# A change to a kernel

A Trainium2 kernel in raw Bass for eight cores. Each change is traced through the code before it is run; then its result is given, and at the end why.

## The inputs

From the reference program:

~~~python
D_MODEL = 1024
BATCH = 4
SEQ = 8192
DEPTH = 1
CHUNK = 64
MIX_WIDTH = D_MODEL
CONV_WIDTH = MIX_WIDTH // 2
CONV_GROUPS = 8
CONV_K = 3
GMLP_WIDTH = MIX_WIDTH - CONV_WIDTH
GMLP_HEADS = 8
GMLP_HEAD_DIM = GMLP_WIDTH // GMLP_HEADS
GMLP_BLOCK = 128
D_FF = 4 * D_MODEL
IN_PROJ = 3 * CONV_WIDTH + 2 * GMLP_WIDTH
EPS = 1e-6
kernel_name = "hybrid_conv_gmlp_parallel_block"
def setup_inputs(seed: int = 0) -> dict:
    key = jax.random.key(seed)
    ks = jax.random.split(key, 16)
    f32 = jnp.float32
    nrm = lambda k, shape, scale: (jax.random.normal(k, shape, f32) * scale)
    return {
        "x": jax.random.normal(ks[0], (BATCH, SEQ, D_MODEL), f32),
        "norm1_g": 1.0 + nrm(ks[1], (DEPTH, D_MODEL), 0.02),
        "w_in": nrm(ks[2], (DEPTH, D_MODEL, IN_PROJ), D_MODEL ** -0.5),
        "conv_w": nrm(ks[3], (DEPTH, CONV_WIDTH, CONV_K), CONV_K ** -0.5),
        "gmlp_ln_g": 1.0 + nrm(ks[4], (DEPTH, GMLP_WIDTH), 0.02),
        "gmlp_ln_b": nrm(ks[5], (DEPTH, GMLP_WIDTH), 0.02),
        "gmlp_ws": nrm(ks[6], (DEPTH, GMLP_HEADS, GMLP_BLOCK, GMLP_BLOCK), GMLP_BLOCK ** -0.5),
        "gmlp_bs": 1.0 + nrm(ks[7], (DEPTH, GMLP_HEADS, GMLP_BLOCK), 0.02),
        "out_norm_conv_g": 1.0 + nrm(ks[8], (DEPTH, CONV_WIDTH), 0.02),
        "out_norm_gmlp_g": 1.0 + nrm(ks[9], (DEPTH, GMLP_WIDTH), 0.02),
        "w_out": nrm(ks[10], (DEPTH, MIX_WIDTH, D_MODEL), MIX_WIDTH ** -0.5),
        "norm2_g": 1.0 + nrm(ks[11], (DEPTH, D_MODEL), 0.02),
        "w_up": nrm(ks[12], (DEPTH, D_MODEL, D_FF), D_MODEL ** -0.5),
        "w_down": nrm(ks[13], (DEPTH, D_FF, D_MODEL), D_FF ** -0.5),
        "final_g": 1.0 + nrm(ks[14], (D_MODEL,), 0.02),
    }
~~~

## The kernel

This version passes the check below. Parts that the changes do not touch are left out, as marked.

~~~python
import contextlib
import random
import numpy as np
import concourse.bass as bass
import concourse.mybir as mybir
from concourse.bass_utils import run_bass_kernel_spmd
F32 = mybir.dt.float32
BF16 = mybir.dt.bfloat16
F16 = mybir.dt.float16
ALU = mybir.AluOpType
AF = mybir.ActivationFunctionType
NCORES = 8
D = 1024
SEQ = 8192
BATCH = 4
TOK = SEQ * BATCH // NCORES
MT = 512
NMT = TOK // MT
NGRP = NMT // 2
EPS = 1e-6
NPRM = 52
HW = 32
KB = 1024
PG = 512
TH = 256
ENGS = ("pe", "act", "dve", "pool", "sp")
DMA_FIRST, DMA_LAT = 2.3, {"sp": 2.0, "act": 2.0, "pool": 3.5}
# ... lines 28 to 33 left out
    def __init__(self, log):
        self.ops, self.left, self.phys = [], 0, None
        self.full, self.seeded = True, False
        log.append(self)
    def __getitem__(self, ix):
        return Late(self, lambda t: t[ix])
    def keys(self):
        return [("ps", id(self))]
class Late:
    def __init__(self, bank, fn):
        self.bank, self.fn = bank, fn
    def rearrange(self, *a, **k):
        return Late(self.bank, lambda t: self.fn(t).rearrange(*a, **k))
    def ap(self):
        return self.fn(self.bank.phys)
def real(x):
    return x.ap() if isinstance(x, Late) else x
class Queues:
    def __init__(self, rate=310e3):
        self.rate, self.t, self.work = rate, DMA_FIRST, {"sp": [], "pool": []}
# ... lines 54 to 68 left out
    def issue(self, eng, t, nbytes, weight):
        if t > self.t:
            self.drain(self.work, t)
            self.t = t
        self.work[eng].append([float(nbytes), weight])
        return self.drain({q: [list(x) for x in w] for q, w in self.work.items()}, 1e9)[eng] + DMA_LAT[eng]
class Sched:
    def __init__(self):
        self.ops = []
        self.last_w = {}
        self.readers = {}
    def add(self, eng, fn, reads=(), writes=(), occ=0.1, dur=None, dma_key=None, nbytes=0, key=None, banks=(), margin=0.0,
            packet=1.0):
        op = Op()
        op.margin, op.packet = margin, packet
# ... lines 84 to 94 left out
        op.deps, op.needs_inc, op.sem, op.semval, op.waits = [], False, None, None, []
# ... lines 96 to 174 left out
    def push(self, order, est, lat=0.12, dma_rate=290e3):
# ... lines 176 to 186 left out
        def dur(o):
            return o.dur if o.dma_key is None else o.occ + o.nbytes / dma_rate + DMA_LAT[o.eng] + 2 * o.margin
        while True:
            best = None
            for e in ENGS:
                if not ready[e]:
                    continue
                horizon = min(t_free[e], max(o.late - dur(o) + o.occ for o in ready[e]))
                o = max((o for o in ready[e] if o.late - dur(o) + o.occ >= horizon), key=lambda o: (o.start, o.idx))
                if best is None or (horizon, o.idx) > best[0]:
                    best = ((horizon, o.idx), o)
# ... lines 198 to 201 left out
            if o.dma_key is not None:
                dma_free = min(dma_free, o.late - DMA_LAT[o.eng] - 2 * o.margin) - o.nbytes / dma_rate
                end = min(end, dma_free)
            t_free[o.eng] = end - o.occ
            if not o.fixed:
                o.key = t_free[o.eng]
            for d in o.deps:
                d.late = min(d.late, t_free[o.eng] - lat)
                left[d] -= 1
                if not left[d]:
                    ready[d.eng].append(d)
    def place(self, ops, phys, lat=0.12):
        free = [[t, 0.0, [], False] for t in phys]
        for op in ops:
            op.succs = []
            op.npred = len(op.deps)
            op.ready_t = 0.0
        for op in ops:
# ... lines 220 to 231 left out
        while True:
            best = None
            for e in ENGS:
                lst = ready[e]
                if not lst:
                    continue
                soon = min((f[1] for f in free), default=1e9)
                soon_full = min((f[1] for f in free if f[3]), default=1e9)
                def ready_at(o):
                    if o.opens is None:
                        return o.ready_t
                    if len(free) <= reserve and o.idx > unopened[max(0, min(len(free), len(unopened)) - 1)]:
                        return 1e9
                    return max(o.ready_t, soon_full if o.opens.seeded else soon)
                horizon = max(t_free[e], min(ready_at(o) for o in lst))
                if horizon >= 1e9:
                    continue
                op = min((o for o in lst if ready_at(o) <= horizon), key=lambda o: (o.key, o.idx))
                if best is None or (horizon, op.idx) < best[0]:
                    best = ((horizon, op.idx), op)
# ... lines 252 to 255 left out
            if op.opens is not None:
                f = min((f for f in free if f[3] or not op.opens.seeded), key=lambda f: (max(f[1], st), f[3], f[1]))
                free.remove(f)
                op.opens.phys = f[0]
# ... lines 260 to 270 left out
            if op.dma_key is not None:
                op.finish = queues.issue(op.eng, st + op.occ, op.nbytes, op.packet) + op.margin
            else:
                op.finish = st + op.dur - op.occ + occ
            order.append(op)
            for b in op.banks:
                b.left -= 1
                if b.left == 0:
                    last = [o for o in b.ops if o.eng != "pe"] + [o for o in b.ops if o.eng == "pe"][-1:]
                    free.append([b.phys, max(o.finish for o in b.ops) + lat, last, b.full])
            for sc in op.succs:
                sc.npred -= 1
                sc.ready_t = max(sc.ready_t, op.finish + lat)
                if sc.npred == 0:
                    ready[sc.eng].append(sc)
        return order
    def resolve(self):
        keys = []
        for op in self.ops:
            op.waits = [d for d in op.deps if not (d.eng == "pe" and op.eng == "pe")]
            for d in op.waits:
                d.needs_inc = True
            if op.dma_key is not None:
                op.needs_inc = True
                if op.dma_key not in keys:
                    keys.append(op.dma_key)
        return keys
    def assign(self, eng_sems, dma_sems):
        cnt = {e: 0 for e in ENGS}
        dcnt = {}
        for op in self.ops:
            if op.dma_key is not None:
                dcnt[op.dma_key] = dcnt.get(op.dma_key, 0) + 16
                op.sem, op.semval = dma_sems[op.dma_key], dcnt[op.dma_key]
            elif op.needs_inc:
                cnt[op.eng] += 1
                op.sem, op.semval = eng_sems[op.eng], cnt[op.eng]
        self.final_dma = dict(dcnt)
# ... lines 309 to 326 left out
class Arena:
    def __init__(self, nc, base):
        self.nc, self.base = nc, base
    def buf(self, name, off, shape, dt):
        esz = 4 if dt == F32 else 2
        n = int(np.prod(shape))
        t = self.nc.alloc_sbuf_tensor_at(name, [128] + list(shape), dt, offset=self.base + off)
        return Buf(t, off, n * esz // (shape[0] if len(shape) > 1 else 1))
class Buf:
    def __init__(self, t, off, stride):
        self.t, self.off, self.stride = t, off, stride
    def __getitem__(self, ix):
        return self.t[ix]
    def keys(self, i=0, n=1):
        a = self.off + i * self.stride
        b = self.off + (i + n) * self.stride
        return [("sb", p) for p in range(a // PG, (b + PG - 1) // PG)]
    def cols(self, i, n, lo, hi):
        return [("sb", p) for j in range(i, i + n) for p in
                range((self.off + j * self.stride + lo) // PG, (self.off + j * self.stride + hi + PG - 1) // PG)]
def build_program():
    nc = bass.Bass("TRN2", target_bir_lowering=False)
    S = Sched()
    def din(name, shape):
        return nc.dram_tensor(name, shape, F32, kind="ExternalInput").ap()
    xT = din("xT", [NMT, 128, 8 * MT])
    xq = din("xq", [NMT, 128, 4, 4 * TH])
    xh = din("xh", [128, 8, HW])
    prm_d = din("prm", [128, NPRM])
    bsf_d = din("bsf", [128, 4, 128])
    wst_d = din("wst", [128, 8, 128])
    win_d = din("win", [5, 2, 128, 2048])
    wo_d = din("wo", [2, 128, 4 * 1024])
    wup_d = din("wup", [16, 128, 2048])
    wdn_d = din("wdn", [16, 128, 2048])
    oT = nc.dram_tensor("oT", [NMT, 128, 8 * MT], F32, kind="ExternalOutput").ap()
    x1_d = nc.dram_tensor("x1_s", [NMT, 128, 8 * MT], F32, kind="Internal").ap()
    es = contextlib.ExitStack()
    with es:
        base = (nc.sbuf_base + 1023) // 1024 * 1024
        ar = Arena(nc, base)
        PS = [es.enter_context(nc.psum_tensor(f"PS{i}", [128, MT], F32)) for i in range(8)]
        PRM = ar.buf("PRM", 0, [NPRM], F32)
        ONESD = ar.buf("ONESD", 256, [128], BF16)
        ONESE = ar.buf("ONESE", 512, [128], BF16)
        ONE1 = ar.buf("ONE1", 768, [64], F16)
        SMALL = ar.buf("SMALL", 1 * KB, [64], F32)
        IDN = ar.buf("IDN", 1280, [2, 128], F16)
        BIAS = ar.buf("BIAS", 2 * KB, [4, 128], F32)
        WST = ar.buf("WST", 4 * KB, [8, 128], F16)
        BIASK = BIAS.keys(0, 4)
        EPST = SMALL[:, 0:1]
        LNS, LNR, WMEAN, MSV = SMALL[:, 4:8], SMALL[:, 8:12], SMALL[:, 16:24], SMALL[:, 24:28]
        EPS2T = SMALL[:, 1:2]
        o = 6
        WV, WC, WX, WU, WB = [ar.buf(f"WIN{i}", (o + 14 * i) * KB, [7, 4, TH], F16) for i in range(5)]
        WIN = [WV, WU, WC, WX, WB]
        HD = ar.buf("HD", (o + 70) * KB, [4, 4, TH], F16)
        HR = [ar.buf("HR0", (o + 152) * KB, [4, 4, TH], F16), ar.buf("HR1", (o + 78) * KB, [4, 4, TH], F16)]
        WO = ar.buf("WO", (o + 86) * KB, [7, 4, MT], F16)
        YN = ar.buf("YN", (o + 114) * KB, [7, 4, TH], F16)
        Z = ar.buf("Z", (o + 128) * KB, [4, 640], F32)
        YA = ar.buf("YA", (o + 138) * KB, [4, MT], F32)
        VH = ar.buf("VH", (o + 146) * KB, [4, MT], F16)
        RSX = ar.buf("RSX", (o + 150) * KB, [MT], F32)
        V = ar.buf("V", (o + 160) * KB, [4, MT], F32)
        XQ = ar.buf("XQ", (o + 160) * KB, [4, 4, TH], BF16)
        YB = ar.buf("YB", (o + 168) * KB, [4, MT], F32)
        OB = [ar.buf(f"OB{i}", (o + 176 + 8 * i) * KB, [4, MT], F32) for i in range(2)]
        T = ar.buf("T", (o + 192) * KB, [4, TH], F32)
        DUMP = [ar.buf(f"DUMP{i}", (o + 192 + i) * KB, [MT], BF16) for i in range(2)]
        SQ = ar.buf("SQ", (o + 192) * KB, [4, MT], BF16)
        RSY = ar.buf("RSY", (o + 196) * KB, [MT], F32)
        MSB = [ar.buf(f"MSB{i}", (o + 198 + i) * KB, [MT], BF16) for i in range(2)]
        H2 = ar.buf("H2", o * KB, [7, 4, MT], F16)
        RING = [ar.buf(f"RING{i}", (o + 28 + 7 * i) * KB, [7, 4, 128], F16) for i in range(6)]
        A2 = ar.buf("A2", (o + 70) * KB, [8, 7, MT], BF16)
        SN = [ar.buf(f"SN{i}", (o + 132 + 6 * i) * KB, [3, MT], F32) for i in range(3)]
        SN4 = ar.buf("SN4", (o + 150) * KB, [MT], F32)
        RS2 = [ar.buf(f"RS2{i}", (o + 126 + 2 * i) * KB, [MT], F32) for i in range(3)]
        XS = [ar.buf(f"XS{i}", (o + 152 + 4 * i) * KB, [2, MT], F32) for i in range(2)]
        FSQ = [ar.buf(f"FSQ{i}", (o + a) * KB, [2, MT], BF16) for i, a in enumerate((160, 162, 152, 154))]
        RSL = [ar.buf(f"RSL{i}", (o + 164 + 2 * i) * KB, [MT], F32) for i in range(2)]
        EM = [ar.buf(f"EM{i}", (2 + i) * KB, [MT], BF16) for i in range(4)]
        R = [ar.buf("RA", (o + 168) * KB, [8, MT], F32), ar.buf("RB", (o + 184) * KB, [8, MT], F32)]
        assert base + (o + 200) * KB <= nc.sbuf_top
        XH = YB[:, 0, 0:8 * HW].rearrange("p (k j) -> p k j", k=8)
        RSH = YB[:, 1, 0:HW]
        CH = YB[:, 2, 0:4 * HW].rearrange("p (c j) -> p c j", c=4)
        ZH = YB[:, 3, 0:4 * HW].rearrange("p (c j) -> p c j", c=4)
        HQ = [ar.buf("HQ0", (o + 138) * KB, [8, HW], BF16), ar.buf("HQ1", (o + 139) * KB, [8, HW], F16)]
        SQH, HH = HQ[0][:, :, :], HQ[1][:, :, :]
        WSB = [ar.buf(f"WSB{i}", (o + 176 + 2 * i) * KB, [MT], F32) for i in range(3)]
        BSF = WSB[2][:, :].rearrange("p (c i) -> p c i", c=4)
        WSF = [WSB[i][:, :].rearrange("p (h i) -> p h i", h=4) for i in range(2)]
        G1, G2, GF, GCONV, GGM, GLN, BLN, CW = 0, 8, 16, 24, 28, 32, 36, 40
        CONST, ONES = [("const",)], [("const0",)]
        def pcol(b, k):
            return PRM[:, b + k:b + k + 1]
        rot = {}
        def nxt(name, n):
            v = rot.get(name, 0)
            rot[name] = (v + 1) % n
            return v
        banks = []
        def bank8(full=True):
            b = Bank(banks)
            b.full = full
            return b
        def pe(bank, mms, reads):
            def fn(e):
                ins = None
                for (o_, l, r, st, sp) in mms:
                    ins = e.matmul(real(o_), lhsT=l, rhs=r, start=st, stop=sp, skip_group_check=True)
                return ins
            occ = sum(max(r.shape[-1], 64) for (_o, _l, r, _s, _p) in mms) / 2370.0
            S.add("pe", fn, reads=reads, writes=bank.keys(), occ=occ, dur=occ + 0.2, banks=[bank])
        def act(out, in_, func, reads, writes, n=MT, **kw):
            aps = sum(1 for v in kw.values() if not isinstance(v, (int, float)))
            S.add("act", lambda e: e.activation(out=real(out), in_=real(in_), func=func, **kw), reads=reads,
                  writes=writes, occ=(n / 1.2 + 100 + 70 * aps) / 1000, dur=(n / 1.2 + 290 + 70 * aps) / 1000,
                  banks=[v.bank for v in (in_, out) if isinstance(v, Late)])
        def fork(src, dst):
            dst.seeded = True
            act(dst[:, :], src[:, :], AF.Identity, src.keys(), dst.keys())
        def dve(fn, reads, writes, n=MT, rate=1, src=None):
            S.add("dve", fn, reads=reads, writes=writes, occ=(n / rate + 90) / 960,
                  dur=(n / rate + 237) / 960, banks=[src.bank] if isinstance(src, Late) else [])
        def tt(out, in0, in1, op, reads, writes, n=MT, rate=1):
            dve(lambda e: e.tensor_tensor(out=out, in0=real(in0), in1=in1, op=op), reads, writes, n, rate, in0)
        def stt(out, in0, scalar, in1, op0, op1, reads, writes, n=MT):
            dve(lambda e: e.scalar_tensor_tensor(out=out, in0=real(in0), scalar=scalar, in1=in1, op0=op0, op1=op1),
                reads, writes, n + 53, 1, in0)
        def scale(ap, col, keys, n):
            dve(lambda e: e.tensor_scalar(out=ap, in0=ap, scalar1=col, scalar2=None, op0=ALU.mult), keys + CONST,
                keys, n, 4)
        def dma(eng, out, in_, reads, writes, dkey, nbytes, key=None, margin=0.5, packet=1.0, **kw):
            S.add(eng, lambda e: e.dma_start(out=out, in_=in_, **kw), reads=reads, writes=writes, dma_key=dkey,
                  nbytes=nbytes, occ=0.6 if eng == "sp" else 1.0, key=key, margin=margin, packet=packet)
        def rstd(out_ap, bank, n, writes, power=-0.5, eps=EPST):
            act(out_ap, bank[:, 0:n], AF.Ln, bank.keys() + ONES, writes, n=n, bias=eps, scale=1.0)
            act(out_ap, out_ap, AF.Exp, writes, writes, n=n, scale=power)
        def halve(q, n):
            h = n // 2
            tt(q[:, 0:h, :], q[:, 0:h, :], q[:, h:n, :], ALU.add, q.keys(0, n), q.keys(0, h), n=h * MT, rate=2)
        def stats(src, q, ones, extra):
            bank = bank8()
            for j in (0, 2):
                act(q[:, j:j + 2, :], src[:, j:j + 2, :], AF.Square, src.keys(j, 2), q.keys(j, 2), n=2 * MT)
            halve(q, 4)
            pe(bank, [(bank[:, :], ones[:, :], v, j == 0, j == 2) for j, v in enumerate((q[:, 0, :], q[:, 1, :], extra[:, :]))],
               q.keys(0, 2) + extra.keys() + ONES)
            return bank
        def first(n=[-1000]):
            n[0] += 1
            return n[0]
        def load_x(m, chain=None, n=2):
            for j in range(0, 4, n):
                after = [] if chain is None else chain[-3]
                landed = [("landed", "x", m, j)]
                dma("pool", HR[m % 2][:, j:j + n, :, :], xq[m, :, j:j + n, :].rearrange("p q (k t) -> p q k t", k=4),
                    after, HR[m % 2].keys(j, n) + landed, ("xl", m % 2, j), 4 * 128 * 1024 * n,
                    key=first() if m < 2 else None, margin=0.5 if m < 2 else 2.0, packet=1.7)
                if chain is not None:
                    chain.append(landed)
        QUAD = ((3, 2), (4, 1))
        def h_sums(m):
            v = HR[m % 2]
            tt(HD[:, 0:2, :, :], v[:, 0:2, :, :], v[:, 1:3, :, :], ALU.subtract, v.keys(0, 3), HD.keys(0, 2), n=8 * TH,
               rate=2)
            tt(HD[:, 2, :, :], HD[:, 1, :, :], v[:, 0, :, :], ALU.subtract, HD.keys(1) + v.keys(0), HD.keys(2), n=4 * TH,
               rate=2)
            tt(HD[:, 3, :, :], v[:, 3, :, :], HD[:, 2, :, :], ALU.add, HD.keys(2) + v.keys(3), HD.keys(3), n=4 * TH,
               rate=2)
        def form(m, b):
            h, i = (HD, (0, 2, 5, 6).index(b)) if b in (0, 2, 5, 6) else (HR[m % 2], b - 1)
            return h[:, i, :, :], h.keys(i)
        def x_stats(m):
# ... lines 505 to 513 left out
            pe(bt, [(bt[:, t:t + 1], XQ[:, 2 - 2 * (t // 2), j, 128 * (t % 2):128 * (t % 2) + 128], ONESD[:, 0:1],
                     t == 0 and j == 0, j == 1) for t in range(4) for j in range(2)], k + ONES)
            act(MSV, bt[:, 0:4], AF.Identity, bt.keys(), [("msv",)], n=4, scale=512.0 * EPS)
            act(msb[:, :], bank[:, :], AF.Identity, bank.keys(), msb.keys(), scale=4.0 * EPS)
            rstd(RSX[:, :], bank, MT, RSX.keys(), -1.0)
        def halo():
            act(SQH, XH, AF.Square, YB.keys(0), HQ[0].keys(), n=256)
            bank = bank8(False)
            pe(bank, [(bank[:, 0:HW], ONESD[:, :], SQH[:, k, :], k == 0, k == 7) for k in range(8)],
               HQ[0].keys() + ONES)
            rstd(RSH, bank, HW, YB.keys(1))
            tt(HH, XH, RSH.unsqueeze(1).broadcast_to([128, 8, HW]), ALU.mult, YB.keys(0, 2), HQ[1].keys(), n=8 * HW)
        WQ = ((0, 3), (1, 2))
        def halo_part(w, read):
            bank = bank8(False)
            pe(bank, [(bank[:, HW * c:HW * (c + 1)], w[:, WQ[k // 4][c // 2], k % 4, 128 * (c % 2):128 * (c % 2) + 128],
                       HH[:, k, :], k == 0, k == 7) for c in range(4) for k in range(8)], HQ[1].keys() + w.keys(0, 4))
            read(bank[:, 0:4 * HW].rearrange("p (c j) -> p c j", c=4), bank)
        def halo_c():
            halo_part(WC, lambda v, b: act(CH, v, AF.Identity, b.keys(), YB.keys(2), n=4 * HW))
        def halo_x():
            halo_part(WX, lambda v, b: tt(ZH, v, CH, ALU.mult, b.keys() + YB.keys(2), YB.keys(3), n=4 * HW))
            dve(lambda e: e.tensor_copy(out=Z[:, :, 126:128], in_=ZH[:, :, HW - 2:HW]), YB.keys(3),
                [k for c in range(4) for k in Z.cols(c, 1, 504, 512)], n=8)
        def quad(b, i, h, off=0):
            lo = off + TH * h
            return b[:, 2 * i:2 * i + 2, lo:lo + TH], b.cols(2 * i, 2, 4 * lo, 4 * (lo + TH))
        def two(bank):
            return bank[:, :].rearrange("p (u t) -> p u t", u=2)
        def copy(dst, bank):
            act(dst[0], two(bank), AF.Identity, bank.keys(), dst[1])
        def plus(dst, bank):
            tt(dst[0], two(bank), dst[0], ALU.add, bank.keys() + dst[1], dst[1])
        def times(dst, bank):
            tt(dst[0], two(bank), dst[0], ALU.mult, bank.keys() + dst[1], dst[1])
        def unit(prod, q11, q21, q12, q22):
            bA, bC, bD = bank8(), bank8(), bank8()
            prod(bA, P1, True, False)
            fork(bA, bD)
            prod(bD, P2, False, True)
            q11(bD)
            prod(bC, P5, True, False)
            copy(q22, bC)
            prod(bA, P6, False, False)
            copy(q12, bA)
            prod(bC, P3, False, True)
            plus(q12, bC)
            prod(bA, P7, False, False)
            plus(q22, bA)
            prod(bA, P4, False, True)
            q21(bA)
        def tprod(m, w):
            def prod(bank, p, first, last):
                a, b = p
                h, hk = form(m, b)
                pe(bank, [(bank[:, TH * u:TH * (u + 1)], w[:, a, k, 128 * u:128 * (u + 1)], h[:, k, :],
                           first and u == 0 and k == 0, last and k == 3) for u in range(2) for k in range(4)],
                   hk + w.keys(a))
            return prod
        def plain(w, evac):
            for oc in range(4):
                bank = bank8()
                for kk in range(2):
                    for h in range(2):
                        q, i = WQ[kk][oc // 2], QUAD[kk][h] - 1
                        pe(bank, [(bank[:, TH * h:TH * (h + 1)], w[:, q, k, 128 * (oc % 2):128 * (oc % 2) + 128],
                                   HR[0][:, i, k, :], kk == 0 and h == 0 and k == 0, kk == 1 and k == 3) for k in range(4)],
                           HR[0].keys(i) + w.keys(q))
                evac(oc, bank)
        def plain_v():
            for t in range(4):
                bank = bank8()
                for kk in range(2):
                    i, u = QUAD[kk][t // 2] - 1, 128 * (t % 2)
                    w, wk = ((WV[:, 0:4:3, :, :], WV.keys(0) + WV.keys(3)), (WV[:, 1:3, :, :], WV.keys(1, 2)))[kk]
                    pe(bank, [(bank[:, :], HR[0][:, i, k, u:u + 128], w[:, :, k, :], kk == 0 and k == 0, kk == 1 and k == 3)
                              for k in range(4)], HR[0].keys(i) + wk)
                act(V[:, t, :], bank[:, :], AF.Identity, bank.keys(), V.keys(t))
        def stage_v(m):
            def vprod(bank, p, first, last):
                a, b = p
                h, hk = form(m, b)
                pe(bank, [(bank[:, TH * u:TH * (u + 1)], h[:, k, 128 * u:128 * (u + 1)], WV[:, a, k, :],
                           first and u == 0 and k == 0, last and k == 3) for u in range(2) for k in range(4)],
                   hk + WV.keys(a))
            def vq(i, h):
                return V[:, 2 * h:2 * h + 2, TH * i:TH * (i + 1)], V.cols(2 * h, 2, 4 * TH * i, 4 * TH * (i + 1))
            if m:
                unit(vprod, lambda b: copy(vq(0, 0), b), lambda b: copy(vq(1, 0), b),
                     vq(0, 1), vq(1, 1))
            else:
                plain_v()
            for hh in range(2):
                for t in (2 * hh, 2 * hh + 1):
                    act(VH[:, t, :], V[:, t, :], AF.Square, V.keys(t), VH.keys(t) + [("lns", t)],
                        n=MT + 170, accum_out=LNS[:, t:t + 1])
                ln, lk = LNR[:, 2 * hh:2 * hh + 2], [("lnr", hh)]
                tt(ln, LNS[:, 2 * hh:2 * hh + 2], MSV[:, 2 * hh:2 * hh + 2], ALU.add,
                   [("lns", 2 * hh), ("lns", 2 * hh + 1), ("msv",)], lk, n=2)
                act(ln, ln, AF.Ln, lk + CONST, lk, n=2, bias=EPS2T, scale=1.0 / 512.0)
                act(ln, ln, AF.Exp, lk, lk, n=2, scale=-0.5)
                for t in (2 * hh, 2 * hh + 1):
                    act(VH[:, t, :], V[:, t, :], AF.Identity, V.keys(t) + lk, VH.keys(t), scale=LNR[:, t:t + 1])
        def gated(m, w, y):
            if m == 0:
                o_ = 128 if y is Z else 0
                plain(w, lambda c, b: tt(y[:, c, o_:o_ + MT], b[:, :], y[:, c, o_:o_ + MT], ALU.mult,
                                         b.keys() + y.cols(c, 1, 4 * o_, 4 * o_ + 2048),
                                         y.cols(c, 1, 4 * o_, 4 * o_ + 2048)))
                return
            t1, t2 = (T[:, 0:2, :], T.keys(0, 2)), (T[:, 2:4, :], T.keys(2, 2))
            off = 128 if y is Z else 0
            unit(tprod(m, w), lambda b: times(quad(y, 0, 0, off), b), lambda b: times(quad(y, 1, 0, off), b), t1, t2)
            v = y[:, :, off + TH:off + 2 * TH]
            k = y.cols(0, 4, 4 * (off + TH), 4 * (off + 2 * TH))
            tt(v, T[:, :, :], v, ALU.mult, T.keys(0, 4) + k, k, n=2 * MT)
        def stage_c(m):
            if m == 0:
                return plain(WC, lambda c, b: act(Z[:, c, 128:640], b[:, :], AF.Identity, b.keys(),
                                                  Z.cols(c, 1, 512, 2560)))
            unit(tprod(m, WC), lambda b: copy(quad(Z, 0, 0, 128), b), lambda b: copy(quad(Z, 1, 0, 128), b),
                 quad(Z, 0, 1, 128), quad(Z, 1, 1, 128))
        def stage_x(m):
            gated(m, WX, Z)
            for i in range(2):
                v, zk = Z[:, :, 128 + TH * i:128 + TH * (i + 1)], Z.cols(0, 4, 512 + 4 * TH * i, 512 + 4 * TH * (i + 1))
                tt(v, v, RSX[:, TH * i:TH * (i + 1)].unsqueeze(1).broadcast_to([128, 4, TH]), ALU.mult, zk + RSX.keys(),
                   zk, n=4 * TH)
            for c in range(4):
                zk = Z.cols(c, 1, 504, 2560)
                act(YA[:, c, :], Z[:, c, 128:640], AF.Identity, zk + CONST, YA.keys(c), scale=pcol(CW, 3 * c + 2))
                for i in (1, 0):
                    stt(YA[:, c, :], Z[:, c, 126 + i:638 + i], pcol(CW, 3 * c + i), YA[:, c, :], ALU.mult, ALU.add,
                        zk + YA.keys(c) + CONST, YA.keys(c))
            act(Z[:, :, 126:128], Z[:, :, 638:640], AF.Identity, [k for c in range(4) for k in Z.cols(c, 1, 2552, 2560)],
                [k for c in range(4) for k in Z.cols(c, 1, 504, 512)], n=8)
        def stage_s(m):
            for c in range(4):
                bS = bank8()
                pe(bS, [(bS[64 * hh:64 * hh + 64, t * 128:(t + 1) * 128],
                         VH[:, t, (2 * c + hh) * 64:(2 * c + hh + 1) * 64], WST[:, 2 * c + hh, :], t == 0, True)
                        for t in range(4) for hh in range(2)], VH.keys(0, 4) + WST.keys(0, 8))
                bias_b = BIAS[:, c, :].unsqueeze(1).broadcast_to([128, 4, 128])
                stt(YB[:, c, :].rearrange("p (t i) -> p t i", t=4), bS[:, :].rearrange("p (t i) -> p t i", t=4),
                    pcol(GLN, c), bias_b, ALU.mult, ALU.add, bS.keys() + BIASK + CONST, YB.keys(c))
        def y_norm(m, src, quads):
            rstd(RSY[:, :], stats(src, SQ, ONESE, MSB[m % 2]), MT, RSY.keys(), eps=EPS2T)
            for i, q in enumerate(quads):
                ts = slice(i * TH, (i + 1) * TH)
                tt(YN[:, q, :, :], src[:, :, ts], RSY[:, ts].unsqueeze(1).broadcast_to([128, 4, TH]), ALU.mult,
                   src.keys(0, 4) + RSY.keys(), YN.keys(q), n=2 * MT)
        def y_norms(m):
            y_norm(m, YA, QUAD[0])
            y_norm(m, YB, QUAD[1])
            tsum(lambda i, j, d: YN[:, i:j:d, :, :], lambda j: YN.keys(j), 2 * MT)
        def out_proj(m):
            for dc in (0, 2):
                def prod(bank, p, first, last):
                    a, b = p
                    pe(bank, [(bank[:, TH * u:TH * (u + 1)], WO[:, a, k, (dc + u) * 128:(dc + u + 1) * 128],
                               YN[:, b, k, :], first and u == 0 and k == 0, last and k == 3)
                              for u in range(2) for k in range(4)],
                       YN.keys(b) + WO.keys(a))
                ob = OB[dc // 2]
                unit(prod, lambda b: copy(quad(ob, 0, 0), b), lambda b: copy(quad(ob, 1, 0), b), quad(ob, 0, 1),
                     quad(ob, 1, 1))
                for i, j in enumerate((dc // 2, dc // 2 + 2)):
                    rows = ob[:, 2 * i:2 * i + 2, :]
                    def part(a):
                        return a[m, :, 2 * MT * j:2 * MT * (j + 1)].rearrange("p (k t) -> p k t", k=2)
                    dma("pool", rows, part(xT), ob.keys(2 * i, 2), ob.keys(2 * i, 2), ("xa", j), 4 * 128 * 2 * MT,
                        accum_op=ALU.add)
                    dma("sp", part(x1_d), rows, ob.keys(2 * i, 2), [("x1", m, j)], ("xs", j), 4 * 128 * 2 * MT)
        def wsum(p, n):
            tt(p[:, 4, :, :], p[:, 3, :, :], p[:, 2, :, :], ALU.add, p.keys(2, 2), p.keys(4), n=4 * n, rate=2)
            tt(p[:, 3:6:2, :, :], p[:, 0:1, :, :].broadcast_to([128, 2, 4, n]), p[:, 3:5, :, :], ALU.subtract,
               p.keys(0) + p.keys(3, 2), p.keys(3) + p.keys(5), n=8 * n, rate=2)
            tt(p[:, 6, :, :], p[:, 1, :, :], p[:, 5, :, :], ALU.add, p.keys(1) + p.keys(5), p.keys(6), n=4 * n, rate=2)
        def wsum_pe(w):
            for slot, terms in ((4, (3, 2)), (5, (0, -3, -2)), (6, (1, 0, -3, -2)), (3, (0, -3))):
                for hf in (0, 2):
                    bank = bank8()
                    pe(bank, [(bank[:, :], IDN[:, int(t < 0), :], w[:, abs(t), hf:hf + 2, :], i == 0, i == len(terms) - 1)
                              for i, t in enumerate(terms)],
                       [x for t in terms for x in w.keys(abs(t))] + [("idn", 0), ("idn", 1)])
                    act(w[:, slot, hf:hf + 2, :], bank[:, :].rearrange("p (k n) -> p k n", k=2), AF.Identity, bank.keys(),
                        w.keys(slot))
        P1, P2, P3, P4, P5, P6, P7 = (0, 3), (1, 4), (6, 1), (2, 6), (4, 2), (5, 5), (3, 0)
        RG = len(RING)
        def wslot():
            return nxt("ring", RG)
        def load_w(n):
            s, i = wslot(), plan[n]
            p = RING[s]
            dma("pool", p[:, 0:4, :, :], (wup_d if i < 16 else wdn_d)[i % 16].rearrange("p (a k n) -> p a k n", a=4, k=4),
                [], p.keys(0, 4), ("wl", s), 4 * 128 * 2048, margin=3.0, packet=1.7)
            wsum(p, 128)
            return s
        def tsum(v, kf, n, done=[]):
            tt(v(0, 3, 2), v(1, 3, 1), v(2, 4, 1), ALU.subtract, kf(1) + kf(2) + kf(3), kf(0) + kf(2), n=2 * n, rate=2)
            tt(v(5, 6, 1), v(2, 3, 1), v(1, 2, 1), ALU.subtract, kf(1) + kf(2), kf(5), n=n, rate=2)
            tt(v(6, 7, 1), v(4, 5, 1), v(5, 6, 1), ALU.add, kf(4) + kf(5), kf(6) + done, n=n, rate=2)
        def h2_part(g, h):
            m, ms, bank = 2 * g + h, RSL[h], bank8()
            for j in range(4):
                i = nxt("xs", 2)
                xs, f = XS[i], FSQ[min(j, 1)]
                src = x1_d[m, :, 2 * MT * j:2 * MT * (j + 1)].rearrange("p (k t) -> p k t", k=2)
                dma("sp", xs[:, :, :], src, [("x1", m, j)], xs.keys(0, 2), ("xsl", i), 4 * 128 * 2 * MT, margin=4.0)
                for k in (2 * j, 2 * j + 1):
                    q = QUAD[k // 4][h]
                    act(H2[:, q, k % 4, :], xs[:, k % 2, :], AF.Identity, xs.keys(k % 2) + CONST, h2k(q, k % 4),
                        scale=pcol(G2, k))
                act(f[:, :, :], xs[:, :, :], AF.Square, xs.keys(0, 2), f.keys(0, 2), n=2 * MT)
                halve(f, 2)
                if j in (1, 2):
                    tt(FSQ[0][:, 0, :], FSQ[0][:, 0, :], f[:, 0, :], ALU.add, FSQ[0].keys(0) + f.keys(0), FSQ[0].keys(0),
                       rate=2)
                if j >= 2:
                    f = FSQ[j - 2]
                    pe(bank, [(bank[:, :], ONESD[:, :], f[:, 0, :], j == 2, j == 3)], f.keys(0) + CONST)
            act(ms[:, :], bank[:, :], AF.Identity, bank.keys() + CONST, ms.keys(), bias=EPST)
        def h2_stage(g):
            h2_part(g, 0)
            h2_part(g, 1)
            h2_sums()
        def h2_sums():
            tsum(lambda i, j, d: H2[:, i:j:d, :, :], h2k, 4 * MT)
        def h2k(q, k=None):
            a = H2.off + q * 4 * KB + (0 if k is None else k * KB)
            return [("sb", p) for p in range(a // PG, (a + (4 * KB if k is None else KB)) // PG)]
        def a2k(q, j):
            a = A2.off + (q * 7 + j) * KB
            return [("sb", p) for p in range(a // PG, (a + KB) // PG)]
        def load_r(g, o_, pace=[]):
            for h in range(2):
                m = 2 * g + h
                dma("sp", R[h][:, o_::4, :], x1_d[m].rearrange("p (k t) -> p k t", k=8)[:, o_::4, :],
                    [("x1", m, o_ // 2), ("x1", m, 2 + o_ // 2)] + pace, R[h].keys(o_) + R[h].keys(o_ + 4), ("rl", h, o_),
                    4 * 128 * 2 * MT, margin=4.0)
                if o_ == 0:
                    em = EM[2 * (g % 2) + h]
                    act(em[:, :], RSL[h][:, :], AF.Square, RSL[h].keys(), em.keys(), scale=(8.0 * EPS) ** 0.5)
                k = R[h].keys(o_) + R[h].keys(o_ + 4)
                tt(R[h][:, o_::4, :], R[h][:, o_::4, :], RSL[h][:, :].unsqueeze(1).broadcast_to([128, 2, MT]), ALU.mult,
                   k + RSL[h].keys(), k, n=2 * MT)
        def banks_acd():
            return bank8(), bank8(), bank8()
        def up_unit(q, s):
            bA, bC, bD = banks_acd()
            w = RING[s]
            def prod(bank, p, first, last):
                a, b = p
                pe(bank, [(bank[:, :], w[:, a, k, :], H2[:, b, k, :], first and k == 0, last and k == 3)
                          for k in range(4)], h2k(b) + w.keys(a))
            A, C, Dk = bA.keys(), bC.keys(), bD.keys()
            sn = SN[nxt("sn", 3)]
            def add(i, bank):
                tt(sn[:, i, :], bank[:, :], sn[:, i, :], ALU.add, bank.keys() + sn.keys(i), sn.keys(i))
            def snap(i, bank):
                act(sn[:, i, :], bank[:, :], AF.Identity, bank.keys(), sn.keys(i))
            prod(bA, P1, True, False)
            fork(bA, bD)
            prod(bD, P2, False, True)
            prod(bC, P5, True, False)
            snap(0, bC)
            act(sn[:, 2, :], bD[:, :], AF.Relu, Dk, sn.keys(2))
            prod(bA, P6, False, False)
            snap(1, bA)
            prod(bC, P3, False, True)
            add(1, bC)
            act(A2[:, q, 3, :], sn[:, 2, :], AF.Square, sn.keys(2), a2k(q, 3))
            prod(bA, P7, False, False)
            add(0, bA)
            prod(bA, P4, False, True)
            act(SN4[:, :], bA[:, :], AF.Relu, A, SN4.keys())
            act(A2[:, q, 4, :], SN4[:, :], AF.Square, SN4.keys(), a2k(q, 4))
            stt(A2[:, q, 1:3, :], sn[:, 0:2, :], 0.0, sn[:, 0:2, :], ALU.max, ALU.mult, sn.keys(0, 2),
                a2k(q, 1) + a2k(q, 2), n=2 * MT)
            tsum(lambda i, j, d: A2[:, q, i:j:d, :], lambda j: a2k(q, j), MT, [("up", q)])
# ... lines 794 to 810 left out
        def down_unit(o_, s0, s1):
            def prod(bank, p, first, last):
                a, b = p
                for hf, s in enumerate((s0, s1)):
                    w = RING[s]
                    pe(bank, [(bank[:, :], w[:, a, k, :], A2[:, 4 * hf + k, b, :], first and hf == 0 and k == 0,
                               last and hf == 1 and k == 3) for k in range(4)],
                       [x for k in range(4) for x in a2k(4 * hf + k, b)] + w.keys(a))
            def addr(h, d_, bank):
                tt(R[h][:, d_, :], bank[:, :], R[h][:, d_, :], ALU.add, bank.keys() + R[h].keys(d_),
                   R[h].keys(d_))
            winograd(prod, addr, o_)
        def final(g):
            rss = []
            for h in range(2):
                b, rs = R[h], RS2[nxt("rs", 3)]
                rss.append(rs)
                sq = FSQ if g < NGRP - 1 or h == 0 else FSQ[2:]
                bank, em = bank8(), EM[2 * (g % 2) + h]
                pe(bank, [(bank[:, :], ONESD[:, :], em[:, :], True, False)], em.keys() + CONST)
                for j in range(4):
                    f = sq[min(j, 1)]
                    act(f[:, :, :], b[:, j::4, :], AF.Square, b.keys(j) + b.keys(j + 4), f.keys(0, 2), n=2 * MT)
                    halve(f, 2)
# ... lines 835 to 840 left out
                    if g == NGRP - 1:
                        for k in (j, j + 4):
                            act(b[:, k, :], b[:, k, :], AF.Identity, b.keys(k) + CONST, b.keys(k), scale=pcol(GF, k))
                rstd(rs[:, :], bank, MT, rs.keys(), eps=0.0)
            def piece(j, after):
                for h in range(2):
                    b, rs, m = R[h], rss[h], 2 * g + h
                    bk = b.keys(j) + b.keys(j + 4)
                    if g == NGRP - 1:
                        tt(b[:, j::4, :], b[:, j::4, :], rs[:, :].unsqueeze(1).broadcast_to([128, 2, MT]), ALU.mult,
                           bk + rs.keys(), bk, n=2 * MT)
                    else:
                        for k in (j, j + 4):
                            stt(b[:, k, :], b[:, k, :], pcol(GF, k), rs[:, :], ALU.mult, ALU.mult,
                                b.keys(k) + rs.keys() + CONST + after, b.keys(k))
                    dma("sp", oT[m].rearrange("p (k t) -> p k t", k=8)[:, j::4, :],
                        b[:, j::4, :], bk, [("out", m, j)], ("os", h, j), 4 * 128 * 2 * MT)
            return piece
        dma("sp", XH, xh, [], YB.keys(0), ("misc", 4), 128 * KB, key=first())
        dma("sp", PRM[:, :], prm_d, [], [("prm",)], ("misc", 0), 4 * 128 * NPRM, key=first())
        gate = [[], [], []]
        load_x(0, gate, 1)
        def wload(dst, src, keys, name, nbytes):
            landed = [("landed",) + name]
            dma("pool", dst, src, gate[-3], keys + landed, ("w",) + name, nbytes, key=first(),
                packet=1.7)
            gate.append(landed)
        def consts(e):
            e.memset(ONESD[:, :], 1.0 / D)
            e.memset(ONESE[:, :], 1.0 / 512.0)
            e.memset(ONE1[:, :], 1.0)
            e.memset(EPS2T, EPS * EPS)
            e.memset(IDN[:, 0, :], 1.0)
            e.memset(IDN[:, 1, :], -1.0)
            return e.memset(EPST, EPS)
        S.add("dve", consts, writes=[("const0",)], occ=0.6)
        for i in range(2):
            S.add("pool", lambda e, i=i: e.affine_select(out=IDN[:, i, :], in_=IDN[:, i, :], pattern=[[-1, 128]],
                                                         compare_op=ALU.is_equal, fill=0.0, base=0, channel_multiplier=1),
                  reads=[("const0",)], writes=[("idn", i)], occ=0.4)
        dve(lambda e: e.tensor_copy(out=SMALL[:, 32:33], in_=EPST), [("const0",), ("prm",)], CONST, n=1)
        act(SMALL[:, 33:34], EPST, AF.Square, [("const0",)], [("table",)], n=1)
        for _ in range(8):
# ... lines 884 to 886 left out
        x_stats(0)
        def load_w_in(kind, half):
            w = WIN[kind]
            v = (w[:, 0:4:3, :, :], w[:, 1:3, :, :])[half]
            keys = (w.keys(0) + w.keys(3), w.keys(1, 2))[half]
            wload(v, win_d[kind, half].rearrange("p (a k n) -> p a k n", a=2, k=4), keys, ("in", kind, half), 1024 * KB)
            if kind:
                for k in range(4):
                    scale(v[:, :, k, :], pcol(G1, 4 * half + k), keys, MT)
        def mean_v():
            ks = list(range(8))
            def rows(k):
                return (WV[:, 0:4:3, k, :], WV.keys(0) + WV.keys(3)) if k < 4 else (WV[:, 1:3, k - 4, :], WV.keys(1, 2))
            for k in ks:
                act(DUMP[k % 2][:, :].rearrange("p (a n) -> p a n", a=2), rows(k)[0], AF.Identity, rows(k)[1],
                    DUMP[k % 2].keys() + [("wm", k)], n=MT + 170, accum_out=WMEAN[:, k:k + 1])
            dve(lambda e: e.tensor_scalar(out=WMEAN, in0=WMEAN, scalar1=-1.0 / 512.0, scalar2=None, op0=ALU.mult),
                [("wm", k) for k in ks], [("wm", k) for k in ks], n=8)
            for k in ks:
                dve(lambda e, k=k: e.tensor_scalar(out=rows(k)[0], in0=rows(k)[0], scalar1=WMEAN[:, k:k + 1],
                                                   scalar2=pcol(G1, k), op0=ALU.add, op1=ALU.mult),
                    rows(k)[1] + [("wm", k)] + CONST, rows(k)[1], n=MT, rate=4)
        def load_kind(kind):
            load_w_in(kind, 0)
            load_w_in(kind, 1)
            if not kind:
                mean_v()
        def bias():
            for h in range(2):
                dve(lambda e, h=h: e.tensor_copy(out=WST[:, 4 * h:4 * h + 4, :], in_=WSF[h]), WSB[h].keys(),
                    WST.keys(4 * h, 4))
            dve(lambda e: e.memset(WST[64:128, :, 0:64], 0.0), WST.keys(0, 8), WST.keys(0, 8))
            bank = bank8(False)
            pe(bank, [(bank[64 * hh:64 * hh + 64, c * 128:(c + 1) * 128], ONE1[:, :], WST[:, 2 * c + hh, :], True, True)
                      for c in range(4) for hh in range(2)], WST.keys(0, 8) + CONST)
            tt(BIAS[:, :, :], bank[:, :].rearrange("p (c i) -> p c i", c=4),
               PRM[:, BLN:BLN + 4].unsqueeze(2).broadcast_to([128, 4, 128]), ALU.mult, bank.keys() + CONST, BIASK)
            tt(BIAS[:, :, :], BIAS[:, :, :], BSF, ALU.add, BIASK + WSB[2].keys(), BIASK)
        slots = []
        plan = [i for g in range(NGRP) for p in range(2) for i in
                [8 * p + q for q in range(8)] + [16 + 8 * p + q for q in range(8)]]
        pos = {"n": 0}
        def use(n):
            return [slots.pop(0) for _ in range(n)]
        def refill(n):
            for _ in range(n):
                if pos["n"] < len(plan):
                    slots.append(load_w(pos["n"]))
                    pos["n"] += 1
        def up(q):
            (s,) = use(1)
            up_unit(q, s)
            refill(1)
        for m in range(NMT):
            last = m + 1 == NMT
            if m == 0:
                load_kind(2)
                halo_c()
                stage_c(m)
                wsum_pe(WC)
                load_kind(3)
                halo_x()
                stage_x(m)
                wsum_pe(WX)
                load_kind(0)
                stage_v(m)
                wsum_pe(WV)
                after = gate[-3]
                for i, (dst, src) in enumerate(((WSF[0], wst_d[:, 0:4, :]), (WSF[1], wst_d[:, 4:8, :]), (BSF, bsf_d))):
                    dma("sp", dst, src, after, WSB[i].keys(), ("misc", i + 1), 256 * KB, key=first())
                load_kind(1)
                bias()
                load_kind(4)
                load_x(1, gate)
                for i, kk, mm in ((0, 0, 0), (1, 1, 0), (2, 1, 1), (3, 0, 1)):
                    wload(WO[:, i, :, :], wo_d[kk].rearrange("p (k n) -> p k n", k=4)[:, :, MT * mm:MT * (mm + 1)],
                          WO.keys(i), ("o", i), 1024 * KB)
            else:
                stage_v(m)
                y_norms(m - 1)
                stage_c(m)
            if not last:
                if m:
                    load_x(m + 1)
            else:
                h2_part(0, 0)
            if m:
                stage_x(m)
            stage_s(m)
            if m == 0:
                gated(m, WU, YB)
                wsum(WU, TH)
                gated(m, WB, YA)
                wsum(WB, TH)
                h_sums(1)
                x_stats(1)
                for i, kk in enumerate((0, 1, 1, 0)):
                    for k in range(4):
                        scale(WO[:, i, k, :], pcol(GCONV, 4 * kk + k), WO.keys(i), MT)
                wsum(WO, MT)
                continue
            if not last:
                x_stats(m + 1)
            if last:
                h2_part(0, 1)
                h2_sums()
                refill(2)
            gated(m, WU, YB)
            if last:
                refill(2)
            gated(m, WB, YA)
            if last:
                refill(2)
            out_proj(m - 1)
            if not last:
                h_sums(m + 1)
        y_norms(NMT - 1)
        out_proj(NMT - 1)
        piece = None
        for g in range(NGRP):
            for p in range(2):
                for q in range(8):
                    up(q)
                    if p == 0 and q % 2:
                        if piece is not None:
                            piece(q // 2, [("up", (1, 3, 5, 7)[q // 2])])
                        if g > 0:
                            load_r(g, q // 2)
                        else:
                            for o_ in ((0, 1), (2,), (3,))[q // 2 - 1]:
                                load_r(g, o_, [("up", q - 2)])
# ... lines 1018 to 1028 left out
        eng_sems = {e_: es.enter_context(nc.semaphore(f"sem_{e_}")) for e_ in ENGS}
        dma_sems = {k: es.enter_context(nc.semaphore("dma_" + "_".join(str(x) for x in k))) for k in dma_keys}
# ... lines 1031 to 1033 left out
        def _(e):
            S.emit("pe", e)
        @block.scalar
        def _(e):
            S.emit("act", e)
        @block.vector
        def _(e):
            S.emit("dve", e)
        @block.gpsimd
        def _(e):
            S.emit("pool", e)
        @block.sync
        def _(e):
            S.emit("sp", e)
            for k in dma_sems:
                if k[0] == "os":
                    e.wait_ge(dma_sems[k], S.final_dma[k])
    return nc
_CACHE = {}
def _host_inputs(inp):
# ... lines 1054 to 1056 left out
    def cols(v, n):
        return f(v).reshape(n, 128).T
# ... lines 1059 to 1091 left out
    for c in range(NCORES):
        b, half = c // 2, c % 2
        t0 = half * TOK
        xc = x[b, t0:t0 + TOK, :]
        xh = np.zeros((HW, D), np.float32)
        if half == 1:
            xh[HW - 2:HW] = x[b, t0 - 2:t0, :]
        m = dict(shared)
        m["xT"] = np.ascontiguousarray(xc.reshape(NMT, MT, 8, 128).transpose(0, 3, 2, 1)).reshape(NMT, 128, 8 * MT)
        m["xq"] = np.ascontiguousarray(m["xT"].reshape(NMT, 128, 2, 4, 2, TH).transpose(0, 1, 2, 4, 3, 5)
                                       [:, :, [1, 0, 0, 1], [1, 1, 0, 0]]).reshape(NMT, 128, 4, 4 * TH)
        m["xh"] = np.ascontiguousarray(xh.T.reshape(8, 128, HW).transpose(1, 0, 2))
        maps.append(m)
    return maps
def kernel(**inputs):
    if "nc" not in _CACHE:
        _CACHE["nc"] = build_program()
    nc = _CACHE["nc"]
    maps = _host_inputs(inputs)
    res = run_bass_kernel_spmd(nc, maps, core_ids=list(range(NCORES)))
    out = np.empty((BATCH, SEQ, D), np.float32)
    for c in range(NCORES):
        b, half = c // 2, c % 2
        o = np.asarray(res.results[c]["oT"]).reshape(NMT, 128, 8, MT)
        out[b, half * TOK:(half + 1) * TOK, :] = o.transpose(0, 3, 2, 1).reshape(TOK, D)
    return out
~~~

## The check

Each version is built for the chip and then run in the instruction-level simulator with its race detector on. The run must end, and the outputs must be finite and agree with the reference within bounds. A version can fail by a data race, a semaphore race, a deadlock, NaN or inf, wrong values, a read of memory that it has not written, or a refusal by the build. The simulator fills memory that was never written with NaN and refuses most reads of bytes that still belong to an earlier tile.

## Change 1, to the kernel above

~~~diff
--- before.py
+++ after.py
@@ -359,6 +359,7 @@
     wo_d = din("wo", [2, 128, 4 * 1024])
     wup_d = din("wup", [16, 128, 2048])
     wdn_d = din("wdn", [16, 128, 2048])
+    wup16_d = nc.dram_tensor("wup16", [16, 128, 2048], F16, kind="Internal").ap()
     oT = nc.dram_tensor("oT", [NMT, 128, 8 * MT], F32, kind="ExternalOutput").ap()
     x1_d = nc.dram_tensor("x1_s", [NMT, 128, 8 * MT], F32, kind="Internal").ap()
     es = contextlib.ExitStack()
@@ -613,7 +614,8 @@
                 act(ln, ln, AF.Ln, lk + CONST, lk, n=2, bias=EPS2T, scale=1.0 / 512.0)
                 act(ln, ln, AF.Exp, lk, lk, n=2, scale=-0.5)
                 for t in (2 * hh, 2 * hh + 1):
-                    act(VH[:, t, :], V[:, t, :], AF.Identity, V.keys(t) + lk, VH.keys(t), scale=LNR[:, t:t + 1])
+                    act(VH[:, t, :], V[:, t, :], AF.Identity, V.keys(t) + lk,
+                        VH.keys(t) + [("pace", m)] * (t == 3), scale=LNR[:, t:t + 1])
         def gated(m, w, y):
             if m == 0:
                 o_ = 128 if y is Z else 0
@@ -678,12 +680,15 @@
                 unit(prod, lambda b: copy(quad(ob, 0, 0), b), lambda b: copy(quad(ob, 1, 0), b), quad(ob, 0, 1),
                      quad(ob, 1, 1))
                 for i, j in enumerate((dc // 2, dc // 2 + 2)):
-                    rows = ob[:, 2 * i:2 * i + 2, :]
-                    def part(a):
-                        return a[m, :, 2 * MT * j:2 * MT * (j + 1)].rearrange("p (k t) -> p k t", k=2)
-                    dma("pool", rows, part(xT), ob.keys(2 * i, 2), ob.keys(2 * i, 2), ("xa", j), 4 * 128 * 2 * MT,
-                        accum_op=ALU.add)
-                    dma("sp", part(x1_d), rows, ob.keys(2 * i, 2), [("x1", m, j)], ("xs", j), 4 * 128 * 2 * MT)
+                    dma("pool", x1_d[m, :, 2 * MT * j:2 * MT * (j + 1)].rearrange("p (k t) -> p k t", k=2),
+                        ob[:, 2 * i:2 * i + 2, :], ob.keys(2 * i, 2) + [("x1", m, j)], [("x1", m, j)], ("xa", j),
+                        6 * 128 * 2 * MT, accum_op=ALU.add)
+        def copy_x(m):
+            for j in range(4):
+                cs = slice(2 * MT * j, 2 * MT * (j + 1))
+                dma("sp", x1_d[m, :, cs], xT[m, :, cs], [("pace", max(m, 1))], [("x1", m, j)], ("xc", j), 5 * 128 * 2 * MT, margin=4.0)
+        def prep(i, at):
+            dma("pool", wup16_d[i], wup_d[i], [("pace", at)], [("wu", i)], ("wp", i % 3), 6 * 128 * 2048, margin=4.0)
         def wsum(p, n):
             tt(p[:, 4, :, :], p[:, 3, :, :], p[:, 2, :, :], ALU.add, p.keys(2, 2), p.keys(4), n=4 * n, rate=2)
             tt(p[:, 3:6:2, :, :], p[:, 0:1, :, :].broadcast_to([128, 2, 4, n]), p[:, 3:5, :, :], ALU.subtract,
@@ -705,8 +710,12 @@
         def load_w(n):
             s, i = wslot(), plan[n]
             p = RING[s]
-            dma("pool", p[:, 0:4, :, :], (wup_d if i < 16 else wdn_d)[i % 16].rearrange("p (a k n) -> p a k n", a=4, k=4),
-                [], p.keys(0, 4), ("wl", s), 4 * 128 * 2048, margin=3.0, packet=1.7)
+            if i < 16:
+                dma("sp", p[:, 0:4, :, :], wup16_d[i].rearrange("p (a k n) -> p a k n", a=4, k=4), [("wu", i)],
+                    p.keys(0, 4), ("wl", 0, s), 2 * 128 * 2048, margin=3.0)
+            else:
+                dma("pool", p[:, 0:4, :, :], wdn_d[i - 16].rearrange("p (a k n) -> p a k n", a=4, k=4), [],
+                    p.keys(0, 4), ("wl", 1, s), 4 * 128 * 2048, margin=3.0, packet=1.7)
             wsum(p, 128)
             return s
         def tsum(v, kf, n, done=[]):
@@ -937,6 +946,7 @@
             (s,) = use(1)
             up_unit(q, s)
             refill(1)
+        preps = list(range(16))
         for m in range(NMT):
             last = m + 1 == NMT
             if m == 0:
@@ -965,6 +975,12 @@
                 stage_v(m)
                 y_norms(m - 1)
                 stage_c(m)
+            for _ in range(min(3, len(preps)) if m else 0):
+                prep(preps.pop(0), m)
+            if m:
+                copy_x(m - 1)
+            if m == NMT - 1:
+                copy_x(m)
             if not last:
                 if m:
                     load_x(m + 1)
~~~

### Trace

1. The hunks, in order.
   - `wup16_d`: new Internal DRAM tensor, F16, [16, 128, 2048].
   - `stage_v`: the activation for t = 3 also writes the key `("pace", m)`.
   - `out_proj`: the accumulate into `ob` from `xT` and the sp store to `x1_d` become one pool accumulate from `ob` into `x1_d`, semaphore `("xa", j)`. The `("xs", j)` semaphores disappear.
   - `copy_x`: sp DRAM-to-DRAM copy `xT` to `x1_d`, semaphore `("xc", j)`.
   - `prep`: pool casting copy `wup_d` to `wup16_d`, semaphore `("wp", i % 3)`.
   - `load_w`: up weights come from `wup16_d` on sp with `("wl", 0, s)`, down weights on pool with `("wl", 1, s)`.
   - The main loop gains `preps`, three `prep` calls per m, `copy_x(m - 1)`, and `copy_x(7)` at the last trip.

2. Sizes. TOK = 8192*4/8 = 4096, so NMT = 8 and NGRP = 4. `wup16_d[i]` holds [128, 2048] and the view `p (a k n)` with a = 4, k = 4 gives n = 128, matching `p[:, 0:4, :, :]` of RING, which is F16. The sp load therefore does no cast. `prep` casts F32 to F16 on pool; the Trainium skill's DMA page ties cast and accumulate to GpSimd and plain copies suit SP. Operands are legal. No SBUF is added.

3. Is each `pace` key written before it is read? `[("pace", m)] * (t == 3)` is a one-item list at t = 3. `stage_v(m)` is added earlier in trip m than the preps and copies. `prep(i, m)` reads `("pace", m)`. `copy_x(m - 1)` reads `("pace", max(m - 1, 1))`: trip 1 gives pace 1, trip 2 gives pace 1 again, trip 3 gives pace 2, trip 7 gives pace 6 and then pace 7 for `copy_x(7)`. Every one has a writer by then.

4. Preps by hand. Trip 1: i = 0, 1, 2. Trip 2: 3, 4, 5. Trip 5: 12, 13, 14. Trip 6: 15. Trip 7: none. The first `refill(2)` is in trip 7, so every `("wu", i)` has its writer before `load_w` reads it. Later groups reread the same rows, with no second writer. Data order for `wup16_d` is closed by the `("wu", i)` key.

5. Data order on `x1_d`. `copy_x(m)` writes `("x1", m, j)` at trip m+1, before `out_proj(m)` in that trip adds `reads ... [("x1", m, j)]` and writes the same key. For m = 7, `copy_x(7)` precedes `out_proj(7)`, which follows the loop. `h2_part` and `load_r` read `("x1", m, j)`, whose last writer is now the accumulate. `h2_part(0, 0)` at trip 7 follows `out_proj(0)` at trip 1. The values are x plus the projection, as before, so the arithmetic holds provided each wait means what it should.

6. `ob` reuse. The next `copy` into `ob` writes `ob.keys`, which the earlier accumulate read, so it waits for that accumulate. This also separates consecutive `("xa", j)` transfers: the accumulate of m+1 depends on `ob` writes that wait for the accumulate of m. That semaphore is never shared by two transfers in flight.

7. Do the `wl` semaphores have the same property? Each load writes `p.keys(0, 4)` of slot s, and `wsum` reads and rewrites those keys. The next load into s waits for them, whichever queue issues it. The split by queue gives each semaphore one issuer. This closes.

8. Does `("xc", j)` have it? `assign` gives the count per key: `dcnt[op.dma_key] = dcnt.get(op.dma_key, 0) + 16`. So `copy_x(0)` piece j has value 16 and `copy_x(1)` piece j has 32. The accumulate of `out_proj(0)` waits for `("xc", j)` to reach 16. The destinations differ (`("x1", 0, j)` and `("x1", 1, j)`), `xT` is never written and carries no key, and no SBUF buffer is involved. The only declared read of both copies is `("pace", 1)`.

9. Could another sp instruction order them? In this span sp carries no stores now, since `xs` is gone; the `misc` loads belong to trip 0 and `h2_part` starts at trip 7. Both copies can be issued once pace 1 is met. Issue order on sp does not give completion order: the skill's DMA page says completion is not FIFO per issuing engine, and that two DMAs in flight sharing one semaphore can satisfy a wait for 16 with increments of the later one. A wait for 16 can thus be met by some of the engines of `copy_x(0)` and some of `copy_x(1)`. The accumulate would then read-modify-write rows that the copy has not yet filled.

10. Does an unseen rule close it? `resolve` builds `op.waits` from `op.deps` only, and uses `dma_key` only to collect names. `Sched.__init__` holds `last_w` and `readers`, with no table of the last transfer per semaphore. Part of `add` is left out, so an automatic dependency between transfers of one key cannot be excluded. In the old code every repeated key was tied to a buffer (`xs` to `ob`, `xsl` to XS, `rl` and `os` to R), and one-shot weight loads had their own semaphores `("w",) + name` with explicit `landed` chaining. Nothing printed relied on automatic ordering.

11. `("wp", i % 3)` has the same form. `prep(0)` has value 16, `prep(3)` value 32, and they wait for pace 1 and pace 2. Pace 2 comes from the ScalarE work of `stage_v(2)`, which does not depend on `wup16_d`. `prep(3)` can start while `prep(0)` is still in flight, and `load_w` for i = 0 waits for 16. By trip 7 that would usually have landed in time, but no printed dependency orders the increments.

12. Deadlock: preps and copies wait only for earlier activations, accumulates for copies, loads for preps. The added dependencies all run forward in program order, so no cycle appears.

13. Weighing. Shapes, casts, DRAM keys, reuse of `ob` and ring slots close. The open point is `("xc", j)`, where the first two copies share both their semaphore and their only declared start condition; `("wp", i % 3)` comes second. The first to be met is the wait of the accumulate in `out_proj(0)`. The forecast is a semaphore race, with doubt only for the part of `add` that is left out.

Verdict before the run: it fails with a semaphore race (chance of passing: 36 in 100).

### Result

The version failed with a semaphore race.

~~~text
SemaphoreRace: Pool (I-14110) waits for semaphore $131 dma_xc_2 >= 16, which can be met by SP (I-14526) (incremented it to 16) and also by SP (I-14530) (incremented it to 32): on hardware the wait may pass after either.
~~~

## Trying a fix

Step 8 with step 9 found this fault: `dma_xc_2` is `("xc", 2)`, the value 16 belongs to `copy_x(0)` and 32 to `copy_x(1)`, both started by `("pace", 1)`. Each copy must wait for the previous copy of its piece; `("wp", i % 3)`, step 11, needs the same chain.

~~~diff
--- before.py
+++ after.py
@@ -687,7 +687,9 @@
             for j in range(4):
                 cs = slice(2 * MT * j, 2 * MT * (j + 1))
-                dma("sp", x1_d[m, :, cs], xT[m, :, cs], [("pace", max(m, 1))], [("x1", m, j)], ("xc", j), 5 * 128 * 2 * MT, margin=4.0)
+                dma("sp", x1_d[m, :, cs], xT[m, :, cs], [("pace", max(m, 1))] + [("xcd", j)] * (m > 0),
+                    [("x1", m, j), ("xcd", j)], ("xc", j), 5 * 128 * 2 * MT, margin=4.0)
         def prep(i, at):
-            dma("pool", wup16_d[i], wup_d[i], [("pace", at)], [("wu", i)], ("wp", i % 3), 6 * 128 * 2048, margin=4.0)
+            dma("pool", wup16_d[i], wup_d[i], [("pace", at)] + [("wu", i - 3)] * (i > 2), [("wu", i)], ("wp", i % 3),
+                6 * 128 * 2048, margin=4.0)
         def wsum(p, n):
             tt(p[:, 4, :, :], p[:, 3, :, :], p[:, 2, :, :], ALU.add, p.keys(2, 2), p.keys(4), n=4 * n, rate=2)
~~~

Every later increment of `("xc", j)` and `("wp", i % 3)` now comes after the increments that earlier waits counted, so those waits have one meaning. No semaphore or buffer is added, and every new dependency points backward in program order, so no cycle arises. The main risk is a second fault that the first message hid, in the new DRAM traffic or in the reordered schedule; the printed keys for `ob` and the ring slots appear sound. Chance of passing: 84 in 100.

The patched version passed the check.

The run confirms that the chained version passes in the simulator; it was not run on a chip. The patch cures the reported race. That a key read becomes a wait for its last writer rests on lines of `add` that are left out; the passing run agrees with it. It gives up the overlap of one piece's copies for consecutive m, and of preps three apart. Nor "must" each copy wait for its predecessor: separate semaphores would also do. The `("wp", i % 3)` hunk was not tested alone, so its need is not proven.

## Why change 1 failed

The deciding rule is one of the semaphore: an increment that a wait did not count is harmless when it is ordered after that wait or after the increments that the wait counted. Before the change, `("xs", j)` met it through the rows of `ob`, rewritten only after the store had read them. The copies, from `xT` into different rows, touch no such buffer.

A chip could be harmed. The Trainium skill's DMA page says that engines finish independently and that a later DMA sharing the semaphore can fill the count early. The accumulate could then read rows not yet copied, and a late copy would overwrite its sum (not run).

The trace in hindsight. The forecast was right, by the right cause; steps 8 and 9 decided it. Three slips, without effect: step 10 says that `resolve` uses `dma_key` only to collect names, but it also sets `op.needs_inc`; step 9 says "the `misc` loads belong to trip 0", but `("misc", 0)` and `("misc", 4)` are issued before the loop, and only 1 to 3 belong to trip 0; step 7 says that `wsum` "reads and rewrites those keys", but of slots 0 to 3 it rewrites only slot 3. Step 10 left open an automatic dependency in the unprinted part of `add`; the result shows that none ordered these two copies.

To carry over. When a change adds DMAs whose destinations differ on every trip but whose semaphore is reused, check that the later transfer depends on the earlier transfer or on the consumer of its count; data keys for distinct DRAM rows give no such order.
